# A change to a kernel

A Trainium2 kernel in raw Bass. Each change is traced through the code before it is run; then its result is given, and at the end why.

## The inputs

From the reference program:

~~~python
D_MODEL = 1024
BATCH = 1
SEQ = 256
DEPTH = 2
MEM_LEN = 256
CONV_CH = D_MODEL // 4
CONV_WIDTH = 31
CONV_PAD = (CONV_WIDTH - 1) // 2
DIFF_HEADS = 4
DIFF_W = D_MODEL // 2
DIFF_DV = DIFF_W // DIFF_HEADS
DIFF_DH = DIFF_DV // 2
DIFF_QK_W = DIFF_HEADS * 2 * DIFF_DH
MEM_HEADS = 4
MEM_W = D_MODEL // 4
MEM_DH = MEM_W // MEM_HEADS
MIX_W = CONV_CH + DIFF_W + MEM_W
IN_W = 2 * CONV_CH + 2 * DIFF_QK_W + DIFF_W + MEM_W
D_FF = 4 * D_MODEL
N_BUCKETS = 32
MAX_DISTANCE = 128
Q_BLOCK = 128
ALPHA = (2.0 * DEPTH) ** 0.25
BETA = (8.0 * DEPTH) ** -0.25
LN_EPS = 1e-5
DEPTH_2 = 1
CHUNK = 64
EPS = 1e-6
ATTN_HEADS = 16
HEAD_DIM = 64
Q_RANK = 256
KV_RANK = 128
IDX_HEADS = 16
IDX_DIM = 64
TOPK_MAX = 256
NUM_BUCKETS = 32
D_INNER = 2 * D_MODEL
SSD_HEADDIM = 64
SSD_HEADS = D_INNER // SSD_HEADDIM
SSD_GROUPS = 8
D_STATE = 128
CONV_W = 4
CONV_DIM = D_INNER + 2 * SSD_GROUPS * D_STATE
D_FF_2 = -(-8 * D_MODEL // (3 * 256)) * 256
IN_COLS = int(sum(IN_SIZES))
def setup_inputs(seed=0):
    out = dict(first_inputs(seed))
    for name, value in second_inputs(seed + 1).items():
        if name != "x":
            out[name + "_2"] = value
    return out
def setup_inputs(seed=0):
    import zlib
    import numpy as np
    out = dict(_drawn_inputs(seed))
    spreads = {}
    factors = {'conv_b': 7.12,
     'conv_ln_g': 8.0,
     'conv_ln_b': 8.0,
     'lambda_q1': 3.715,
     'lambda_k1': 3.048,
     'lambda_q2': 4.105,
     'lambda_k2': 4.213,
     'diff_norm_g': 8.0,
     'post_norm_mix_2': 3.797,
     'pre_norm_ffn_2': 2.833,
     'post_norm_ffn_2': 4.113,
     'q_norm_2': 5.859,
     'kv_norm_2': 8.0,
     'rel_bias_2': 4.253,
     'kidx_norm_2': 6.589,
     'conv_b_2': 8.0,
     'd_skip_2': 3.568,
     'ssd_norm_2': 4.002}
    for name, (base, spread) in spreads.items():
        noise = np.random.default_rng([zlib.crc32(name.encode()), seed]).standard_normal(out[name].shape)
        drawn = base * np.exp(spread * noise) if base else spread * noise
        out[name] = __import__('jax').numpy.asarray(drawn.astype(out[name].dtype))
    for name, factor in factors.items():
        out[name] = (out[name] * factor).astype(out[name].dtype)
    return out
~~~

## The kernel

This version passes the check below. Parts that the changes do not touch are left out, as marked.

~~~python
from contextlib import ExitStack
import numpy as np
import concourse.bass as bass
from concourse import mybir
ALU = mybir.AluOpType
ACT = mybir.ActivationFunctionType
F32 = mybir.dt.float32
I32 = mybir.dt.int32
X = mybir.AxisListType.X
P = 128
T = 256
TT = T // P
D = 1024
DC = D // P
DEPTH = 2
FF = 4 * D
FC = FF // P
# ... lines 18 to 22 left out
RING = 3
ACCS = 4
UCOLS = 512
UROWS = 8
LAYER_UNITS = 30
ADA_UP, ADA_DOWN = (1, 3, 5), (0, 2, 4)
LAYER_ACCS = 20
OUT_BANKS = (2, 3, 0, 1)
H, Q = T // 2, UCOLS // 2
UP_UNITS, DOWN_UNITS = FF // UCOLS, 2 * (FF // (UROWS * P))
FFN_UNITS = UP_UNITS + DOWN_UNITS
# ... lines 34 to 40 stand in the diff
SHARED_ROWS = {"emb_ln_g": (0, 8), "emb_ln_b": (8, 8), "ada_b_2": (16, 48), "pre_norm_mix_2": (64, 8),
               "post_norm_mix_2": (72, 8), "pre_norm_ffn_2": (80, 8), "post_norm_ffn_2": (88, 8),
               "q_norm_2": (96, 2), "kv_norm_2": (98, 1), "ssd_norm_2": (99, 16), "c_2": (115, 8)}
def layer_units():
    units = [("w_mem_kv", 0, 8, 0, 512)]
    units += [("w_in", 0, 8, c, min(UCOLS, 2304 - c)) for c in range(0, 2304, UCOLS)]
    units += [("w_out", 0, 8, c, UCOLS) for c in range(0, D, UCOLS)]
    ada = [("ada_w_2", 0, 8, j * UCOLS, UCOLS) for j in range(6)]
    for j in range(UP_UNITS):
        units += [("w_up", 0, 8, j * UCOLS, UCOLS)]
        if j in ADA_UP:
            units += [ada.pop(0)]
    for j in range(DOWN_UNITS):
        units += [("w_down", j // 2 * UROWS, 8, j % 2 * UCOLS, UCOLS)]
        if j in ADA_DOWN:
            units += [ada.pop(0)]
    assert len(units) == LAYER_UNITS
    return units
def ffn_positions():
    names = [u[0] for u in layer_units()]
    return ([n for n, name in enumerate(names) if name in ("w_up", "w_down")],
            [n for n, name in enumerate(names) if name == "ada_w_2"])
# ... lines 63 to 65 left out
HEADS2 = 16
# ... lines 67 to 77 left out
COL_Z, COL_XBC, COL_DT, COL_GA, COL_GB = 464, 2512, 6608, 6640, 7664
def block_units():
    def cols(name, first, n, kn=8):
        return [[(name, 0, kn, c, UCOLS, 0)] for c in range(first, first + n, UCOLS)]
    units = [[("w_in_2", 0, 8, 0, COL_Z, 0)], [("w_uq_2", 0, 2, 0, 2048, 0)], [("w_qidx_2", 0, 2, 0, 1024, 0)]]
# ... lines 83 to 91 left out
BLOCK_UNITS = block_units()
EARLY_BIAS = 3
BIAS_END = (2, 4, 6, 13, 15, 17, 19, 21)
def tail_units():
# ... lines 96 to 98 left out
    for n in range(first_z, len(BLOCK_UNITS)):
        name, k0, kn = BLOCK_UNITS[n][0][:3]
# ... lines 101 to 104 left out
TAIL = tail_units()
# ... lines 106 to 112 left out
    before = 16 * DEPTH * LAYER_UNITS // RING
# ... lines 114 to 125 left out
def build(nc, a, out, stop=None):
    with ExitStack() as ctx:
        def sb(name, shape, dt=F32):
            return ctx.enter_context(nc.sbuf_tensor(name, shape, dt))
        def sem(name):
            return ctx.enter_context(nc.semaphore(name))
        ring = sb("ring", [P, RING, UROWS, UCOLS])
        ident = sb("ident", [P, P])
        sumcol = sb("sumcol", [P, 1])
        ones = sb("ones", [P, 4, P])
        pcol = sb("pcol", [P, 5, P])
# ... lines 137 to 145 left out
        hid = sb("hid", [P, FC, T])
        big = sb("big", [P, 32, T])
        memT, bias1 = big[:, 0:8, :], big[:, 8:16, :]
# ... lines 149 to 151 left out
        small, kz = mid[:, 0:12, :], mid[:, 12:24, :].rearrange("p (j c) t -> p j c t", j=2)
        vm, qmT = small[:, 0:2, :], small[:, 2:4, :]
# ... lines 154 to 164 left out
        diff = sb("diff", [32, P])
        groups = sb("groups", [P, 4, HEADS2])
        tab2 = sb("tab2", [32, HEADS2])
        coef = sb("coef", [P, HEADS2])
# ... lines 169 to 200 left out
        bias2 = hid[:, :, :].rearrange("p (t h) s -> p t h s", t=TT)
        xtok2 = hid[:, 0:16, :].rearrange("p a b -> p (a b)").rearrange("p (t d) -> p t d", t=TT)
        ys = hid[:, 16:32, :]
# ... lines 204 to 210 left out
        otok = hid[:, 16:24, :].rearrange("p a b -> p (a b)").rearrange("p (t d) -> p t d", t=TT)
        mod = sb("mod", [P, DEPTH, 24])
        silc = sb("silc", [P, 2, DC])
# ... lines 214 to 220 stand in the diff
        oneh = hid[0:32, 28:30, :].rearrange("p a b -> p (a b)")
        tab1 = sb("tab1", [32, 4])
        bn = sb("bn", [P, TT, 2, 6])
        mv = sb("mv", [P, TT, 2])
# ... lines 225 to 231 stand in the diff
        ptb = ctx.enter_context(nc.psum_tensor("ptb", [P, 4, P], F32))
        pvw = ctx.enter_context(nc.psum_tensor("pvw", [P, 4, P], F32))
        pvb = pvw[:, 0:2, :]
# ... lines 235 to 237 left out
        def halves3(t, kn):
            return t.rearrange("p a b -> p (a b)")[:, 0:3 * kn * H].rearrange("p (i k t) -> p i k t", i=3, k=kn)
# ... lines 240 to 253 left out
        mix2 = hid[:, 0:8, :]
        smix = hid[:, 8:16, :].rearrange("p a b -> p (a b)").rearrange("p (i k t) -> p i k t", i=4, k=4)
        shid2 = [halves3(b, kn) for b, kn in ((hid[:, 0:6, :], 4), (hid[:, 6:12, :], 4), (hid[:, 24:29, :], 3))]
# ... lines 257 to 260 left out
        gain_diag = hid[:, 28:32, :].rearrange("p a (i n) -> p (a i) n", n=P)
        squared = ysq[:, 0, :]
        ssq, ssum, rdown = dtv[:, 0, 0:8].rearrange("p (t i) -> p t i", t=TT), dtv[:, 1, 0:TT], dtv[:, 1, TT:2 * TT]
        z4 = work[:, 0:8, :].rearrange("p (a b) t -> p a b t", a=2)
# ... lines 265 to 270 stand in the diff
        used = sem("used")
        filled = sem("filled")
        drained = sem("drained")
# ... lines 274 to 277 left out
        le_ready, zeroed = sem("le_ready"), sem("zeroed")
# ... lines 279 to 303 left out
        pos_in, consts2_in, adm_ready = sem("pos_in"), sem("consts2_in"), sem("adm_ready")
# ... lines 305 to 314 left out
        units = layer_units()
        block = ctx.enter_context(nc.Block())
        def rows_of(name, dram):
            return dram.rearrange("(r p) -> r p", p=P)
        SMALL_DMAS = len(LAYER_ROWS) + len(SHARED_ROWS) + 4
# ... lines 320 to 328 stand in the diff
            sp.dma_start(lam[:, :, 2:4], a["k_lam"]).then_inc(lam_in, 16)
            for i, name in enumerate(("lambda_q1", "lambda_k1", "lambda_q2", "lambda_k2")):
                sp.dma_start(lqk[:, i, :], a[name].rearrange("(o l) d -> o (l d)", o=1).broadcast_to([P, DEPTH * 64]))\
                    .then_inc(lam_in, 16)
            for name, (r, n) in SHARED_ROWS.items():
                src = a[name].rearrange("b (r p) -> (b r) p", p=P) if name == "c_2" else a[name].rearrange("(r p) -> r p", p=P)
                sp.dma_start(prow[r:r + n, 2, :], src).then_inc(small_in, 16)
            sp.dma_start(prow[:, 3, :], a["conv_w_2"].rearrange("t (c p) -> (t c) p", p=P)).then_inc(small_in, 16)
            sp.dma_start(prow[0:32, 4, :], a["conv_b_2"].rearrange("(c p) -> c p", p=P)).then_inc(small_in, 16)
            for j in range(2):
# ... lines 339 to 351 stand in the diff
                flat = ring[:, s].rearrange("p k n -> p (k n)")
                for name, k0, kn, c0, cn, at_col in parts:
                    if name == "w_uv_2":
                        sp.dma_start(flat[:, 0:1024].rearrange("p (h d) -> p h d", d=64),
                                     a[name].rearrange("h c d -> c h d")).then_inc(loaded[s], 16)
                        continue
                    src = a[name][k0 * P:(k0 + kn) * P, c0:c0 + cn].rearrange("(k p) n -> p k n", p=P)
                    dst = ring[:, s, 0:kn, at_col:at_col + cn] if cn <= UCOLS else flat[:, 0:kn * cn].rearrange("p (k n) -> p k n", n=cn)
                    sp.dma_start(dst, src).then_inc(loaded[s], 16)
            for n in range(2 * TT):
                h, t = n // 2, n % 2
                sp.wait_ge(out_ready, n + 1)
                sp.dma_start(out[0, t * P:(t + 1) * P, 512 * h:512 * h + 512], otok_h[:, t, h, :]).then_inc(stored, 16)
            sp.wait_ge(stored, 16 * 2 * TT)
        @block.gpsimd
        def _(pool):
            for dst, name in ((tri, "k_tri"), (lo, "k_lo"), (diff, "k_diff"), (tab2, "rel_bias_2")):
                pool.dma_start(dst[:, :], a[name]).then_inc(consts2_in, 16)
            pool.dma_start(groups[:, :, :], a["k_groups"]).then_inc(consts2_in, 16)
            for i, name in enumerate(("dt_bias_2", "a_log_2", "d_skip_2")):
                pool.dma_start(per_head[:, i, :], a[name].rearrange("(o h) -> o h", o=1).broadcast_to([P, SSD_HEADS]))\
                    .then_inc(consts2_in, 16)
            positions = a["positions_2"]
            for g in range(4):
                pool.dma_start(posk[32 * g:32 * g + 32, :], positions[:, 64 * g:64 * g + 64].broadcast_to([32, 64])).then_inc(pos_in, 16)
# ... lines 377 to 384 stand in the diff
                    first = h * P * 2 * T + T - 1 - t * P
                    src = strips[first:first + P * (2 * T - 1)].rearrange("(p j) -> p j", p=P)[:, 0:T]
                    pool.dma_start(bias1[:, h * TT + t, :], src).then_inc(bias_in, 16)
            for l in range(DEPTH):
# ... lines 389 to 391 left out
                for q in range(4):
                    a11, a12 = hid[:, 8 * q:8 * q + 4, 0:H], hid[:, 8 * q + 4:8 * q + 8, 0:H]
                    a21, a22 = hid[:, 8 * q:8 * q + 4, H:T], hid[:, 8 * q + 4:8 * q + 8, H:T]
# ... lines 395 to 419 left out
            for q, kn in enumerate((4, 4, 3)):
                c = 8 * q
                pool.wait_ge(hf_ready, min(4 * q + 4, FC2 // 2))
                token_sums2(44 + 4 * q, hid2[:, c:c + kn, 0:H], hid2[:, c + kn:c + 2 * kn, 0:H], hid2[:, c:c + kn, H:T],
                            hid2[:, c + kn:c + 2 * kn, H:T],
                            shid2[q][:, 0], shid2[q][:, 1], hid2[:, c:c + kn, H:T], shid2[q][:, 2])
        @block.scalar
        def _(act):
            steps = Steps(act, act_seq)
            act.sem_inc(drained, ACCS)
# ... lines 430 to 432 left out
            for name, (r, n) in LAYER_ROWS.items():
                if name == "conv_w":
                    src = a[name].rearrange("l t (c p) -> (t c) l p", p=P)
                else:
                    src = a[name].rearrange("l (r p) -> r l p", p=P)
                act.dma_start(prow[r:r + n, 0:DEPTH, :], src).then_inc(small_in, 16)
            bank = [0]
            def full():
                act.wait_ge(filled, bank[0] + 1)
                bank[0] += 1
                return acc[(bank[0] - 1) % ACCS]
            act.preload_act_table_set("natural_log_exp_and_others")
            for j in range(4):
                b = full()
                act.activation(memT[:, 2 * j:2 * j + 2, :], b[:, :, :], ACT.Copy).then_inc(drained, 1)
# ... lines 448 to 467 stand in the diff
                for i in range(2):
                    c = 2 * j + i
                    ins = act.activation(x[:, c, :], b[:, i, :], ACT.Identity, scale=pcol[:, 2, c:c + 1],
                                         bias=pcol[:, 2, 8 + c:9 + c])
                    ins.then_inc(drained if i else x_ready, 1)
# ... lines 473 to 478 left out
            def weights_back(i, n):
                act.wait_ge(t_full, l * STEPS + i + 1)
                act.activation(pt[:, i % 2, 0:n, :], ptb[:, 0:n, :], ACT.Copy).then_inc(pt_ready, 1)
            def output_back(i):
# ... lines 483 to 487 left out
                else:
                    ins = act.activation(dst, pvb[:, 0, :], ACT.Copy)
# ... lines 490 to 505 left out
            def statistics():
                for i in range(2):
                    act.activation(st[:, i, :], full()[:, 0, :], ACT.Copy).then_inc(drained, 1)
# ... lines 509 to 514 left out
            for l in range(DEPTH):
                bank[0] = 0
                def full():
                    act.wait_ge(filled, l * LAYER_ACCS + HEAD_ACCS + bank[0] + 1)
                    bank[0] += 1
# ... lines 520 to 531 stand in the diff
                    ins = biased(ca[:, i, :], b[:, i, :], i)
                ins.then_inc(drained, 1)
                b = full()
                for i in range(2):
                    ins = act.activation(ce[:, i, :], b[:, i, :], ACT.Exp, bias=lcol[:, i:i + 1], scale=-1.0)
                ins.then_inc(drained, 1)
                for j in range(2):
                    b = full()
                    for i in range(2):
                        ins = biased(qT[:, 2 * j + i, :], b[:, i, :], 4 + 2 * j + i)
                    ins.then_inc(drained, 1)
                for j in range(2):
                    b = full()
                    for i in range(2):
                        c = 2 * j + i
                        for m, half in enumerate((slice(0, 64), slice(64, 128))):
                            ins = act.activation(kz[half, m, c, :], b[half, i, :], ACT.Identity, bias=pc[half, 8 + c:9 + c])
                    ins.then_inc(drained, 1)
                for k in range(STEPS + 2):
                    slot(k)
                    if k < 2:
                        b = full()
                        act.activation(v[:, 2 * k:2 * k + 2, :], b[:, :, :], ACT.Copy).then_inc(drained, 1)
                    elif k < 4:
                        b = full()
                        biased(qmT[:, k - 2, :], b[:, 0, :], 14 + k).then_inc(drained, 1)
                    elif k in (4, 6, 8, 10):
                        h = (k - 4) // 2
                        b = full()
                        act.activation(rst[:, h % 2, :], b[:, 0, :], ACT.Ln, bias=LN_EPS).then_inc(drained, 1)
                        act.wait_ge(drained, l * LAYER_ACCS + HEAD_ACCS + ACCS + bank[0])
                        act.activation(rst[:, h % 2, :], rst[:, h % 2, :], ACT.Exp, scale=-0.5).then_inc(rms_ready, 1)
                    if k == 5:
                        b = full()
                        act.activation(cst[:, 0, :], b[:, 0, :], ACT.Copy).then_inc(drained, 1)
# ... lines 567 to 569 left out
                    if k == 7:
                        b = full()
                        act.activation(cst[:, 1, :], b[:, 0, :], ACT.Ln, bias=LN_EPS).then_inc(drained, 1)
                        act.wait_ge(drained, l * LAYER_ACCS + HEAD_ACCS + ACCS + bank[0])
# ... lines 574 to 593 left out
                def first_bank(g):
                    act.wait_ge(ma_full, GROUPS * l + g + 1)
                    act.wait_ge(mz_free, GROUPS * l + g + 1)
                    act.activation(m13, acc[2 * (1 - g % 2)][:, :, :], ACT.Copy).then_inc(ma_free, 1)
                def hidden(g):
# ... lines 599 to 603 left out
                    act.activation(hid[:, 4 * g:4 * g + 4, :], hid[:, 4 * g:4 * g + 4, :], ACT.Square).then_inc(h_ready, 1)
# ... lines 605 to 611 left out
                act.activation(mod[:, l:l + 1, :].rearrange("p o c -> p (o c)"),
                               ptb[:, 0, 0:24], ACT.Copy).then_inc(ada_back, 1)
# ... lines 614 to 622 left out
            def copied(dst, src, func=ACT.Copy, **more):
                act.activation(dst, src, func, **more).then_inc(drained, 1)
            def own_drain():
                act.wait_ge(drained, DONE + bank[0])
# ... lines 627 to 642 left out
            act.wait_ge(consts2_in, 16 * 8)
# ... lines 644 to 680 left out
            def output_back2(i):
                act.wait_ge(o_full, DEPTH * STEPS + i + 1)
                t, j = i // 8, i % 8
                act.activation(q2[:, 2 * j:2 * j + 2, t * P:(t + 1) * P], pvb[:, :, :], ACT.Copy).then_inc(o_drained, 1)
# ... lines 685 to 739 left out
            def first_bank2(k):
                act.wait_ge(ma_full, TAIL_G + k + 1)
                act.wait_ge(mz_free, TAIL_G + k + 1)
                act.activation(quads[:, 6:8, :], acc[2 * ((k + 1) % 2)][:, :, :], ACT.Copy).then_inc(ma_free, 1)
# ... lines 744 to 752 left out
            def square_z(k):
                act.wait_ge(zy_ready, k + 1)
                act.activation(hid[:, 4 * k:4 * k + 4, :], ys[:, 4 * k:4 * k + 4, :], ACT.Square).then_inc(zsq_ready, 1)
# ... lines 756 to 776 left out
            for j in range(4):
                act.wait_ge(xres_ready, 2 * j + 2)
                act.activation(hid[:, 8 + 2 * j:10 + 2 * j, :], x[:, 2 * j:2 * j + 2, :], ACT.Square).then_inc(xsq_ready, 1)
# ... lines 780 to 804 left out
        def _(dve):
            steps = Steps(dve, dve_seq)
            tt, ts, stt = dve.tensor_tensor, dve.tensor_scalar, dve.scalar_tensor_tensor
            dve.sem_inc(s_free, 2)
# ... lines 809 to 814 stand in the diff
            dve.memset(pre[:, :, :, :], 0.0)
            dve.wait_ge(x_in, 16)
            for t in range(TT):
# ... lines 818 to 820 left out
            for t in range(TT):
                ins = dve.bn_aggr(mv[:, t, :], bn[:, t, :, :].rearrange("p a b -> p (a b)"))
            ins.then_inc(xnorm, 1)
# ... lines 824 to 831 stand in the diff
            steps.sync()
            dve.tensor_reduce(le[:, 0, :, :], lpr[:, :, :].rearrange("p i (l d) -> p i l d", l=DEPTH), X, ALU.add)\
               .then_inc(le_ready, 1)
# ... lines 835 to 841 left out
            steps.link(tt(silc[:, 1, :], silc[:, 0, :], pcol[:, 2, 115:123], ALU.mult))
            def logits(i):
                dve.wait_ge(s_full, l * STEPS + i + 1)
                if i < DIFF_STEPS:
                    bias = bias1[:, i:i + 1, :].broadcast_to([P, 2, T])
# ... lines 847 to 852 left out
            def attention(i, diff=False):
# ... lines 854 to 865 left out
            def ada_sums(j):
                n = ADA_AT[j]
                dve.wait_ge(loaded[n % RING], 16 * (LAYER_UNITS // RING * l + n // RING + 1))
# ... lines 869 to 892 left out
            def normalise(drained_value):
                dve.wait_ge(drained, drained_value)
# ... lines 895 to 908 left out
            def weight_sums(u):
# ... lines 910 to 912 left out
                dve.wait_ge(loaded[n % RING], 16 * (LAYER_UNITS // RING * l + n // RING + 1))
# ... lines 914 to 931 left out
            def combine(g):
# ... lines 933 to 941 left out
                tt(pair01, m13[:, 0:1, :].broadcast_to([P, 2, T]), acc[2 * s + 1][:, :, :], ALU.add).then_inc(mb_free, 1)
                dve.wait_ge(mb_free, before + 3)
                dve.wait_ge(mc_full, before + 1)
                tt(pair23, pair01[:, 1:2, :].broadcast_to([P, 2, T]), scr[s][:, :, :], ALU.add).then_inc(c_step, 1)
# ... lines 946 to 951 left out
            dve.wait_ge(consts2_in, 16 * 8)
# ... lines 953 to 959 left out
            steps.link(dve.tensor_copy(postf[:, :], post[:, :]))
            for t in range(TT):
                steps.mark(ts(adm[:, t, :], posq, postf[:, t:t + 1], None, ALU.is_le))
# ... lines 963 to 980 stand in the diff
                steps.mark(ts(lcol[:, 0:2], pc[:, 2:4], -1.0, None, ALU.mult))
                steps.mark(ts(lcol[:, 2:6], pc[:, 12:16], lc[:, 1:2], None, ALU.mult))
                steps.sync()
                ts(lcol[:, 6:7], pc[:, 64:65], lc[:, 2:3], None, ALU.mult).then_inc(cur_ready, 1)
                dve.wait_ge(drained, done + 4)
# ... lines 986 to 990 left out
                for tap in range(1, TAPS):
                    for c in range(2):
                        steps.sync(1)
                        w = pc[:, 65 + 2 * tap + c:66 + 2 * tap + c]
                        ins = stt(cy[:, c, :], upad[:, c, tap:tap + T], w, cy[:, c, :], ALU.mult, ALU.add)
                        if tap == TAPS - 1 and c == 1:
# ... lines 997 to 1002 stand in the diff
                    if k >= 1:
                        attention(k - 1, k - 1 < DIFF_STEPS)
# ... lines 1005 to 1009 left out
                    if k == 5:
                        dve.wait_ge(drained, done + 14)
# ... lines 1012 to 1046 left out
            def bank_out(n):
                dve.wait_ge(drained, DONE + n)
            def times_rstd(dst, src, count):
                dve.wait_ge(rstd_ready, DEPTH + count)
                for j in range(4):
                    pair = slice(2 * j, 2 * j + 2)
                    tt(dst[:, pair, :], src[:, pair, :], over(stw[:, 1, :], 2), ALU.mult).then_inc(yn_ready, 1)
# ... lines 1054 to 1067 left out
            stt(kvn[:, :], kvki[:, 0, :], pcol[:, 2, 98:99], latr[0][:, 1, :], ALU.mult, ALU.mult).then_inc(lat_ready, 1)
            dve.wait_ge(lat_rstd, 2)
            for i in range(2):
                half = slice(64 * i, 64 * i + 64)
# ... lines 1072 to 1075 left out
            def conv2(b2, taps=range(TAPS2)):
                if taps[0] == 0:
                    bank_out(35 + b2)
                for tap in taps:
                    for i in range(2):
                        c = 2 * b2 + i
                        w = pcol[:, 3, 32 * tap + c:32 * tap + c + 1]
                        src = pre[:, b2 % 2, i, tap:tap + T]
# ... lines 1084 to 1108 left out
            def select(t):
# ... lines 1110 to 1112 left out
                src = isc
                for r in range(TOPK // 8):
# ... lines 1115 to 1117 left out
                    src = iwork
# ... lines 1119 to 1202 left out
            def unit_sums(m, t):
                n, k, kn, first, last = TAIL[m]
                w, base = ring[:, n % RING], TAIL_T + 4 * m
                b11, b12, b21, b22 = w[:, 0:kn, 0:Q], w[:, 0:kn, Q:], w[:, kn:2 * kn, 0:Q], w[:, kn:2 * kn, Q:]
                dve.wait_ge(loaded[n % RING], arrived(n))
                if m >= 2 and not TAIL[m - 2][4]:
                    dve.wait_ge(t_free, DEPTH * (DOWN_UNITS - 2) + long_units_before(m - 1))
                tt(t[:, 0, 0:kn], b12, b11, ALU.subtract).then_inc(t_ready, 1)
                tt(b12, b22, b12, ALU.subtract).then_inc(t_ready, 1)
                dve.wait_ge(t_ready, base + 1)
                tt(t[:, 1, 0:kn], b22, t[:, 0, 0:kn], ALU.subtract).then_inc(t_ready, 1)
                dve.wait_ge(t_ready, base + 3)
                tt(t[:, 2, 0:kn], b21, t[:, 1, 0:kn], ALU.subtract).then_inc(t_ready, 1)
            def combine2(k, c11, c12, c21, c22):
# ... lines 1217 to 1224 left out
                tt(flat[:, 2:4, :], flat[:, 1:2, :].broadcast_to([P, 2, T]), scr[s][:, :, :], ALU.add).then_inc(c_step, 1)
# ... lines 1226 to 1238 left out
            def combine2_tokens(k, h):
# ... lines 1240 to 1247 left out
                tt(flat[:, 2:4, :], flat[:, 1:2, :].broadcast_to([P, 2, T]), scr[s][:, :, :], ALU.add).then_inc(c_step, 1)
# ... lines 1249 to 1264 left out
            def gained(k):
                dve.wait_ge(zsq_ready, k + 1)
                for c in range(4 * k, 4 * k + 4):
                    ts(ys[:, c, :], ys[:, c, :], pcol[:, 2, 99 + c:100 + c], None, ALU.mult).then_inc(gy_ready, 1)
# ... lines 1269 to 1283 left out
            def mixed_half(h, i):
                c, half, v = 4 * h, slice(i * H, i * H + H), quads[:, 4 * i:4 * i + 2, :].rearrange("p s (a t) -> p (s a) t", t=H)
                n = 2 * h + i
                tt(v, v, sgb[:, c:c + 4, half], ALU.mult).then_inc(mix_step, 1)
                dve.wait_ge(mix_step, n + 1)
                tt(mix2[:, c:c + 4, half], v, ya[:, c:c + 4, half], ALU.add).then_inc(mix2_ready, 1)
# ... lines 1290 to 1333 left out
            for h in range(2):
                for t in range(TT):
                    dve.wait_ge(filled, HEAD_ACCS + DEPTH * LAYER_ACCS + 85 + 2 + 2 * h + t + 1)
                    dve.tensor_copy(otok_h[:, t, h, :], acc[(85 + 2 + 2 * h + t) % ACCS][:, :, :].rearrange("p a b -> p (a b)"))\
                       .then_inc(drained, 1)
# ... lines 1339 to 1370 left out
        def _(pe):
            bank = [0]
            units_done = [0]
            to_release = [0]
            def mm(dst, w, m, start, stop):
                ins = pe.matmul(dst, w, m, start=start, stop=stop, skip_group_check=True)
                if to_release[0] and not stop:
                    to_release[0] -= 1
                    ins.then_inc(used, 1)
                return ins
            def head_bank():
                b = acc[bank[0] % ACCS]
# ... lines 1383 to 1389 stand in the diff
                for i in range(2):
                    for t in range(TT):
# ... lines 1392 to 1413 stand in the diff
                for i in range(2):
                    for t in range(TT):
                        c = 2 * j + i
                        ins = pe.transpose(b[:, i, t * P:(t + 1) * P], xtok[:, t, c * P:(c + 1) * P], ident[:, :])
                ins.then_inc(filled, 1)
            def scores(i):
# ... lines 1420 to 1422 left out
                for j in range(2):
                    ins = pe.matmul(scr[i % 2][:, j, :], q[:, t * P:(t + 1) * P], kz[:, j, h, :], start=True, stop=True)
                ins.then_inc(s_full, 1)
            def transposes(i, pairs):
                pe.wait_ge(at_ready, l * STEPS + i + 1)
                pe.wait_ge(pt_ready, l * STEPS + i + 1)
                for j in range(pairs):
                    for kt in range(TT):
                        ins = pe.transpose(ptb[:, 2 * j + kt, :], at[:, i % 2, j, kt * P:(kt + 1) * P], ident[:, :])
# ... lines 1432 to 1457 left out
            def product(w, a, dst, first, last, written=None, tokens=False):
                kn = a.shape[1]
# ... lines 1460 to 1470 left out
            def seven(w, t, t_base, group, s, z, z_first, z_wait, a11, a12, a22, s_of, s_sem, s_base, order, first, last,
                      written=(None, None), a22_ready=None, tokens=False):
                kn = a11.shape[1]
                for m in order:
# ... lines 1475 to 1487 left out
                    elif m == "m6":
                        pe.wait_ge(t_ready, t_base + 3)
                        pe.wait_ge(s_sem, s_base + 3)
                        ins = product(t[:, 1, 0:kn], s_of[1], acc[2 * s + 1][:, 1, :], False, last, None, tokens)
                        if last:
                            ins.then_inc(mb_full, 1)
                    elif m == "m5":
# ... lines 1495 to 1498 left out
                        product(t[:, 0, 0:kn], s_of[0], scr[s][:, 1, :], first, last, None, tokens)
                    elif m == "m7":
                        pe.wait_ge(t_ready, t_base + 2)
                        pe.wait_ge(s_sem, s_base + 2)
                        ins = product(w[:, 0:kn, Q:], s_of[2], scr[s][:, 0, :], False, last, None, tokens)
                        if last:
                            ins.then_inc(mc_full, 1)
                    else:
# ... lines 1507 to 1509 left out
                        if z_wait:
                            pe.wait_ge(mz_free, group + 1)
# ... lines 1512 to 1518 stand in the diff
                done = l * LAYER_ACCS + HEAD_ACCS
                def free_bank():
                    pe.wait_ge(drained, done + bank[0] + 1)
                    bank[0] += 1
                    return acc[(bank[0] - 1) % ACCS]
                def ready(n):
                    pe.wait_ge(drained, done + ACCS + n)
                def next_unit():
                    n = units_done[0]
                    pe.wait_ge(loaded[n % RING], 16 * (LAYER_UNITS // RING * l + n // RING + 1))
                    units_done[0] += 1
                    return ring[:, n % RING]
                def features(w, tiles, moving, written=None):
                    for j in range(0, len(tiles), 2):
                        b = free_bank()
                        for i, c in enumerate(tiles[j:j + 2]):
                            for k in range(DC):
                                if written is not None and j == 0 and i == 0:
                                    pe.wait_ge(written[0], written[1] + k + 1)
                                ins = mm(b[:, i, :], w[:, k, c * P:(c + 1) * P], moving[:, k, :], k == 0, k == DC - 1)
                        ins.then_inc(filled, 1)
                def with_residual(t):
                    for c in range(DC):
                        mm(out_bank[t][c // 4][:, c % 4 * P:(c % 4 + 1) * P], y[:, c, t * P:(t + 1) * P], ident[:, :], c % 4 == 0, False)
                def token_tile(t, n, c):
# ... lines 1544 to 1546 left out
                    for i in range(2):
                        ins = mm(out_bank[t][i], mixed[:, c, t * P:(t + 1) * P], ws[i][:, c, :], False, c == 7)
                    if c == 7:
                        ins.then_inc(tok_full, 1)
                def features_back(t, i):
                    pe.wait_ge((ytok_low, ytok_high)[i], TT * l + t + 1)
                    if t:
                        pe.wait_ge((xlow_ready, xhigh_ready)[i], DC * l + 4)
# ... lines 1555 to 1570 stand in the diff
                for k in range(STEPS + 2):
                    if k == 0:
                        ready(8)
                    if k == 2:
                        ready(10)
                    if k == DIFF_STEPS - 1:
                        ready(12)
                    slot(k)
                    if k < 2:
                        if k == 0:
                            w = next_unit()
                        b = free_bank()
                        for kk in range(DC):
                            ins = mm(b[:, :, :], x[:, kk, k * P:(k + 1) * P], w[:, kk, :], kk == 0, kk == DC - 1)
                        ins.then_inc(filled, 1)
                        if k == 1:
                            to_release[0] += 1
                    elif k < 4:
                        if k == 2:
                            w = next_unit()
                        features(w, [k - 2], x)
                        if k == 3:
                            to_release[0] += 1
                    elif k in (4, 6, 8, 10):
# ... lines 1595 to 1597 left out
                        pe.matmul(b[:, 0, :], ones[:, 2, :], osq, start=True, stop=True).then_inc(filled, 1)
                    if k == 5:
# ... lines 1600 to 1603 left out
                        ins.then_inc(filled, 1)
                    if k == 7:
# ... lines 1606 to 1609 left out
                        ins.then_inc(filled, 1)
# ... lines 1611 to 1635 left out
                def statistics():
# ... lines 1637 to 1641 left out
                    last.then_inc(filled, 1)
                    ins.then_inc(filled, 1)
# ... lines 1644 to 1683 left out
            done = DEPTH * LAYER_ACCS + HEAD_ACCS
            def next_unit():
                n = units_done[0]
                pe.wait_ge(loaded[n % RING], arrived(n))
                units_done[0] += 1
                return ring[:, n % RING]
            def mean_squares(semaphore, first, per, src, chunks, which=0, col=0, b=None, last=True):
# ... lines 1691 to 1696 left out
                if last:
                    ins.then_inc(filled, 1)
                return b
            def mean_squares2(semaphore, first, per, src, chunks, which=0):
# ... lines 1701 to 1704 left out
            def bias_products(ci):
                pe.wait_ge(step_ready, ci + 1)
                for t in range(TT):
# ... lines 1708 to 1712 left out
                    ins.then_inc(filled, 1)
# ... lines 1714 to 1726 left out
            ins.then_inc(filled, 1)
# ... lines 1728 to 1731 left out
            ins.then_inc(filled, 1)
# ... lines 1733 to 1744 left out
            ins.then_inc(filled, 1)
            for n in (16, 8):
                w = next_unit().rearrange("p k n -> p (k n)")
                for j in range(0, n, 2):
# ... lines 1749 to 1753 left out
                    ins.then_inc(filled, 1)
# ... lines 1755 to 1780 left out
            for b2 in range(16):
# ... lines 1782 to 1798 left out
                ins.then_inc(filled, 1)
# ... lines 1800 to 1809 left out
            ins.then_inc(filled, 1)
# ... lines 1811 to 1813 left out
            for j in range(4):
                b = free_bank()
                for h in range(4 * j, 4 * j + 4):
                    half = 64 * (h % 2)
                    ins = mm(b[half:half + 64, h // 2 % 2, :], w[:, 64 * h:64 * h + 64], q2[:, h, :], True, True)
                ins.then_inc(filled, 1)
            to_release[0] += 1
            ready(55)
            for u in range(2):
# ... lines 1823 to 1826 left out
                if u == 0:
# ... lines 1828 to 1831 left out
                    mm(b[:, 1, 0:SSD_HEADS], tri[:, 0:P], da[:, 1, :], False, True).then_inc(filled, 1)
                else:
# ... lines 1834 to 1837 left out
                    ins.then_inc(filled, 1)
            pe.wait_ge(silu_done, 4)
            for t in range(TT):
                for j in range(4):
# ... lines 1842 to 1845 left out
                    ins.then_inc(filled, 1)
            def decay_products(g):
# ... lines 1848 to 1851 left out
                mm(flat[:, T:KEPT], xbc[:, 16 + g, P:T], xbc[:, 24 + g, P:T], True, True).then_inc(cb_full, 1)
# ... lines 1853 to 1861 left out
            for g in range(SSD_GROUPS):
# ... lines 1863 to 1873 left out
                for q in range(4):
                    h = 4 * g + q
                    half = slice(64 * (q % 2), 64 * (q % 2) + 64)
                    mm(b[half, q // 2, :], xtok2[:, 0, 64 * h:64 * h + 64], mat[:, g % 2, q, 0:T], True, False)
                    ins = mm(b[half, q // 2, P:T], xtok2[:, 1, 64 * h:64 * h + 64], mat[:, g % 2, q, T:KEPT], False, True)
                ins.then_inc(filled, 1)
            def tail_unit(m, t, a11, a12, a22, s_of, s_sem, s_base, order, written=(None, None), a22_ready=None, tokens=False):
                n, k, kn, first, last = TAIL[m]
# ... lines 1882 to 1907 left out
            for h in range(2):
# ... lines 1909 to 1912 left out
                ins.then_inc(filled, 1)
            banks = [[free_bank() for _ in range(TT)] for _ in range(2)]
            for c in range(DC):
                pe.wait_ge(xres_ready, c + 1)
                for t in range(TT):
                    flat = banks[c // 4][t][:, :, :].rearrange("p a b -> p (a b)")
                    ins = pe.transpose(flat[:, c % 4 * P:(c % 4 + 1) * P], x[:, c, t * P:(t + 1) * P], ident[:, :])
                    if c % 4 == 3:
                        ins.then_inc(filled, 1)
# ... lines 1922 to 1939 left out
def constants():
    rel = np.arange(-(T - 1), T + 1)
    half, exact = 16, 8
# ... lines 1943 to 1959 left out
    diff = np.zeros((32, 32), np.float32)
# ... lines 1961 to 1984 left out
~~~

## The check

Each version is built for the chip and then run in the instruction-level simulator with its race detector on. The run must end, and the outputs must be finite and agree with the reference within bounds. A version can fail by a data race, a semaphore race, a deadlock, NaN or inf, wrong values, a read of memory that it has not written, or a refusal by the build. The simulator fills memory that was never written with NaN and refuses most reads of bytes that still belong to an earlier tile.

## Change 1, to the kernel above

~~~diff
--- before.py
+++ after.py
@@ -34,7 +34,7 @@
 GROUPS = UP_UNITS + 2
 STEPS = 12
 DIFF_STEPS = 8
-HEAD_ACCS = 16
+HEAD_ACCS = 12
 LAYER_ROWS = {"b_in": (0, 18), "conv_b": (18, 2), "conv_ln_g": (20, 2), "conv_ln_b": (22, 2), "b_out": (24, 8),
               "ln1_g": (32, 8), "ln1_b": (40, 8), "ln2_g": (48, 8), "ln2_b": (56, 8), "diff_norm_g": (64, 1),
               "conv_w": (65, 62)}
@@ -214,7 +214,7 @@
         nm = sb("nm", [P, 2, 2])
         zz = sb("zz", [P, 2, 2])
         rz = sb("rz", [P, 2, 2])
-        prow = small[:, 0:3, :].rearrange("p a (b c) -> p (a b) c", c=P)
+        prow = hid[:, 18:21, :].rearrange("p a (b c) -> p (a b) c", c=P)
         lqk = hid[:, 24:26, :].rearrange("p a b -> p (a b)").rearrange("p (i d) -> p i d", i=4)
         lpr = hid[:, 26, :].rearrange("p (i d) -> p i d", i=2)
         le = sb("le", [P, 2, 2, DEPTH])
@@ -225,7 +225,7 @@
         rs0 = sb("rs0", [P, TT])
         xtok = hid[:, 0:8, :].rearrange("p a b -> p (a b)").rearrange("p (t d) -> p t d", t=TT)
         mtok = hid[:, 8:16, :].rearrange("p a b -> p (a b)").rearrange("p (t d) -> p t d", t=TT)
-        offs = hid[:, 16:24, :].rearrange("p a b -> p (a b)").rearrange("p (h j) -> p h j", h=4)
+        offs = hid[0:4, 16:18, :].rearrange("p a b -> p (a b)")
         strips = nc.dram_tensor("strips", (4 * P * 2 * T + T,), F32).ap()
         acc = [ctx.enter_context(nc.psum_tensor(f"acc{i}", [P, 2, T], F32)) for i in range(ACCS)]
         scr = [ctx.enter_context(nc.psum_tensor(f"scr{i}", [P, 2, T], F32)) for i in range(2)]
@@ -265,6 +265,7 @@
         ms = ptb[:, :, :].rearrange("p a b -> p (a b)")[:, 0:T]
         spare = pt[:, :, :, :].rearrange("p i a b -> p (i a b)").rearrange("p (s n) -> p s n", n=T)
         pair45, m13 = spare[:, 0:2, :], spare[:, 2:4, :]
+        ident_in = sem("ident_in")
         consts_in, x_in, mem_in, small_in, bias_out, bias_in = map(sem, (
             "consts_in", "x_in", "mem_in", "small_in", "bias_out", "bias_in"))
         loaded = [sem(f"loaded{i}") for i in range(RING)]
@@ -320,9 +321,17 @@
         @block.sync
         def _(sp):
             sp.sem_inc(used, RING)
+            def layer_unit(l, n):
+                name, k0, kn, c0, cn = units[n]
+                s = n % RING
+                sp.wait_ge(used, l * LAYER_UNITS + n + 1)
+                whole = a[name].rearrange("k (l n) -> l k n", l=DEPTH) if name == "ada_w_2" else a[name]
+                src = whole[l:l + 1, k0 * P:(k0 + kn) * P, c0:c0 + cn]
+                sp.dma_start(ring[:, s, 0:kn, 0:cn], src.rearrange("o (k p) n -> p (o k) n", p=P)).then_inc(loaded[s], 16)
+            sp.dma_start(ident[:, :], a["k_ident"]).then_inc(ident_in, 16)
+            sp.dma_start(mtok, a["mem"][0].rearrange("(t p) d -> p t d", p=P)).then_inc(mem_in, 16)
+            layer_unit(0, 0)
             sp.dma_start(xtok, a["x"][0].rearrange("(t p) d -> p t d", p=P)).then_inc(x_in, 16)
-            sp.dma_start(mtok, a["mem"][0].rearrange("(t p) d -> p t d", p=P)).then_inc(mem_in, 16)
-            sp.dma_start(ident[:, :], a["k_ident"]).then_inc(consts_in, 16)
             sp.dma_start(ones[:, :, :], a["k_ones"]).then_inc(consts_in, 16)
             sp.dma_start(oneh, a["k_onehot"]).then_inc(consts_in, 16)
             sp.dma_start(tab1[:, :], a["rel_bias"]).then_inc(consts_in, 16)
@@ -339,13 +348,8 @@
                 sp.dma_start(prow[32:33, 4, 64 * j:64 * j + 64], a["kidx_norm_2"].rearrange("(o d) -> o d", o=1))\
                     .then_inc(small_in, 16)
             for l in range(DEPTH):
-                for n, (name, k0, kn, c0, cn) in enumerate(units):
-                    s = n % RING
-                    sp.wait_ge(used, l * LAYER_UNITS + n + 1)
-                    whole = a[name].rearrange("k (l n) -> l k n", l=DEPTH) if name == "ada_w_2" else a[name]
-                    src = whole[l:l + 1, k0 * P:(k0 + kn) * P, c0:c0 + cn]
-                    sp.dma_start(ring[:, s, 0:kn, 0:cn], src.rearrange("o (k p) n -> p (o k) n", p=P))\
-                        .then_inc(loaded[s], 16)
+                for n in range(l == 0, LAYER_UNITS):
+                    layer_unit(l, n)
             for n, parts in enumerate(BLOCK_UNITS):
                 s = n % RING
                 sp.wait_ge(used, DEPTH * LAYER_UNITS + n + 1)
@@ -377,8 +381,9 @@
             pool.dma_start(posq, positions.broadcast_to([P, T])).then_inc(pos_in, 16)
             for t in range(TT):
                 pool.dma_start(post[:, t:t + 1], positions[:, t * P:(t + 1) * P].rearrange("o p -> p o")).then_inc(pos_in, 16)
-            pool.wait_ge(drained, ACCS + 8)
-            pool.dma_start(strips[0:4 * P * 2 * T].rearrange("(h p j) -> p h j", p=P, h=4), offs).then_inc(bias_out, 16)
+            pool.wait_ge(drained, ACCS + 7)
+            pool.dma_start(strips[0:4 * P * 2 * T].rearrange("(h p j) -> h p j", p=P, h=4),
+                           offs.unsqueeze(1).broadcast_to([4, P, 2 * T])).then_inc(bias_out, 16)
             pool.wait_ge(bias_out, 16)
             for h in range(4):
                 for t in range(TT):
@@ -448,20 +453,27 @@
             act.wait_ge(xnorm, 1)
             steps.link(act.activation(rs0[:, :], mv[:, :, 1], ACT.Ln, bias=LN_EPS))
             act.activation(rs0[:, :], rs0[:, :], ACT.Exp, scale=-0.5).then_inc(xnorm_exp, 1)
-            for h in range(4):
-                b = full()
-                act.activation(offs[:, h, :], b[:, :, :], ACT.Copy).then_inc(drained, 1)
+            act.wait_ge(zeroed, 2)
+            b = full()
+            for j, half in enumerate((slice(0, 64), slice(64, 128))):
+                ins = act.activation(kz[half, j, 4:6, :], b[half, :, :], ACT.Copy)
+            ins.then_inc(drained, 1)
+            b = full()
+            act.activation(vm, b[:, :, :], ACT.Copy).then_inc(drained, 1)
+            b = full()
+            act.activation(offs, b[0:4, :, :].rearrange("p a b -> p (a b)"), ACT.Copy).then_inc(drained, 1)
             act.wait_ge(lam_in, 16 * 5)
             act.wait_ge(le_ready, 1)
             act.activation(le[:, 1, :, :], le[:, 0, :, :], ACT.Exp).then_inc(lam_exp, 1)
             b = full()
             act.activation(pcol[:, 0:2, 0:127], b[:, :, 0:127], ACT.Copy).then_inc(drained, 1)
-            for i, n in ((2, 123), (3, 128), (4, 33)):
-                b = full()
-                if i == 4:
-                    act.activation(coef[:, :], b[:, 1, 0:HEADS2], ACT.Copy)
-                act.activation(pcol[:, i, 0:n], b[:, 0, 0:n], ACT.Copy).then_inc(drained, 1)
-            act.wait_ge(drained, ACCS + 10)
+            b = full()
+            act.activation(pcol[:, 2, 0:123], b[:, 0, 0:123], ACT.Copy).then_inc(drained, 1)
+            b = full()
+            act.activation(coef[:, :], b[:, 1, 64:64 + HEADS2], ACT.Copy)
+            act.activation(pcol[:, 4, 0:33], b[:, 1, 0:33], ACT.Copy)
+            act.activation(pcol[:, 3, :], b[:, 0, 0:P], ACT.Copy).then_inc(drained, 1)
+            act.wait_ge(drained, ACCS + 9)
             act.activation(silc[:, 0, :], pcol[:, 2, 115:123], ACT.Exp, scale=-1.0).then_inc(silc_exp, 1)
             for j in range(4):
                 b = full()
@@ -520,12 +532,15 @@
                     return acc[(bank[0] - 1) % ACCS]
                 def biased(dst, src, col):
                     return act.activation(dst, src, ACT.Identity, bias=pc[:, col:col + 1])
-                b = full()
-                for j, half in enumerate((slice(0, 64), slice(64, 128))):
-                    ins = act.activation(kz[half, j, 4:6, :], b[half, :, :], ACT.Copy)
-                ins.then_inc(drained, 1)
-                b = full()
-                act.activation(vm, b[:, :, :], ACT.Copy).then_inc(drained, 1)
+                if l == 0:
+                    bank[0] = 2
+                else:
+                    b = full()
+                    for j, half in enumerate((slice(0, 64), slice(64, 128))):
+                        ins = act.activation(kz[half, j, 4:6, :], b[half, :, :], ACT.Copy)
+                    ins.then_inc(drained, 1)
+                    b = full()
+                    act.activation(vm, b[:, :, :], ACT.Copy).then_inc(drained, 1)
                 act.wait_ge(cur_ready, l + 1)
                 b = full()
                 for i in range(2):
@@ -809,6 +824,8 @@
             dve.sem_inc(mb_free, 2)
             dve.sem_inc(mc_free, 2)
             dve.sem_inc(mz_free, 1)
+            dve.memset(kz[64:128, 0, :, :], 0.0).then_inc(zeroed, 1)
+            dve.memset(kz[0:64, 1, :, :], 0.0).then_inc(zeroed, 1)
             steps.mark(dve.memset(upad[:, :, :], 0.0))
             dve.memset(sumcol[:, :], 1.0)
             dve.memset(kiz[:, :, :], 0.0)
@@ -824,8 +841,6 @@
             dve.wait_ge(xnorm_exp, 1)
             for t in range(TT):
                 ts(xtok[:, t, :], xtok[:, t, :], mv[:, t, 0:1], rs0[:, t:t + 1], ALU.subtract, ALU.mult).then_inc(xtok_ready, 1)
-            dve.memset(kz[64:128, 0, :, :], 0.0).then_inc(zeroed, 1)
-            dve.memset(kz[0:64, 1, :, :], 0.0).then_inc(zeroed, 1)
             dve.wait_ge(lam_in, 16 * 5)
             for i in range(2):
                 steps.mark(tt(lpr[:, i, :], lqk[:, 2 * i, :], lqk[:, 2 * i + 1, :], ALU.mult))
@@ -963,18 +978,17 @@
             for i in range(2):
                 half = slice(64 * i, 64 * i + 64)
                 steps.mark(dve.tensor_copy(dskip[half, :], per_head[half, 2, :].rearrange("p (c i) -> p c i", i=2)[:, :, i]))
-            dve.wait_ge(drained, ACCS + 12)
+            dve.wait_ge(drained, ACCS + 10)
             tt(blk[:, :, :], groups[:, :, :], coef[:, :].unsqueeze(1).broadcast_to([P, 4, HEADS2]), ALU.mult).then_inc(blk_ready, 1)
             def bias_steps(ci):
                 if ci >= EARLY_BIAS:
                     dve.wait_ge(filled, HEAD_ACCS + DEPTH * LAYER_ACCS + BIAS_END[ci - EARLY_BIAS])
                 tt(steps_of[ci % 3], over(posqf[:, :], 8), thr[:, 8 * ci:8 * ci + 8].unsqueeze(2).broadcast_to([P, 8, T]),
                    ALU.is_le).then_inc(step_ready, 1)
-            dve.wait_ge(bias_in, 16 * 8)
             for l in range(DEPTH):
                 done = l * LAYER_ACCS + HEAD_ACCS + ACCS
                 dve.wait_ge(x_ready, DC * l + 4)
-                dve.wait_ge(drained, done - 0)
+                dve.wait_ge(drained, done + (0 if l else 2))
                 steps.mark(dve.tensor_copy(pc[:, 0:127], pcol[:, l:l + 1, 0:127].rearrange("p o c -> p (o c)")))
                 steps.mark(dve.tensor_copy(lc[:, :], lam[:, l:l + 1, :].rearrange("p o c -> p (o c)")))
                 steps.sync()
@@ -997,6 +1011,8 @@
                             ins.then_inc(conv_done, 1)
                         else:
                             steps.mark(ins)
+                if l == 0:
+                    dve.wait_ge(bias_in, 16 * 8)
                 for k in range(STEPS + 1):
                     if k < STEPS:
                         logits(k)
@@ -1383,7 +1399,7 @@
                 pe.wait_ge(drained, bank[0] + 1)
                 bank[0] += 1
                 return b
-            pe.wait_ge(consts_in, 16 * 4)
+            pe.wait_ge(ident_in, 16)
             pe.wait_ge(mem_in, 16)
             for j in range(4):
                 b = head_bank()
@@ -1392,22 +1408,36 @@
                         c = 2 * j + i
                         ins = pe.transpose(b[:, i, t * P:(t + 1) * P], mtok[:, t, c * P:(c + 1) * P], ident[:, :])
                 ins.then_inc(filled, 1)
-            for h in range(4):
-                b = head_bank()
-                pe.matmul(b[:, :, :], tab1[:, h:h + 1].broadcast_to([32, P]), oneh, start=True, stop=True)\
-                  .then_inc(filled, 1)
+            def memory_unit(w, bank_of):
+                b = bank_of()
+                for i in range(2):
+                    for k in range(DC):
+                        ins = mm(b[:, i, :], w[:, k, i * P:(i + 1) * P], memT[:, k, :], k == 0, k == DC - 1)
+                ins.then_inc(filled, 1)
+                b = bank_of()
+                for t in range(TT):
+                    for k in range(DC):
+                        ins = mm(b[:, t, :], memT[:, k, t * P:(t + 1) * P], w[:, k, 256:512], k == 0, k == DC - 1)
+                ins.then_inc(filled, 1)
+                to_release[0] += 1
+            pe.wait_ge(loaded[0], 16)
+            pe.wait_ge(drained, ACCS + 4)
+            memory_unit(ring[:, 0], head_bank)
+            pe.wait_ge(consts_in, 16 * 3)
+            b = head_bank()
+            pe.matmul(b[0:4, :, :], tab1[:, :], oneh, start=True, stop=True).then_inc(filled, 1)
             pe.wait_ge(small_in, 16 * SMALL_DMAS)
             b = head_bank()
             for i in range(2):
                 ins = pe.transpose(b[:, i, 0:127], prow[0:127, i, :], ident[0:127, 0:127])
             ins.then_inc(filled, 1)
-            for i, n in ((2, 123), (3, 128), (4, 33)):
-                b = head_bank()
-                ins = pe.transpose(b[:, 0, 0:n], prow[0:n, i, :], ident[0:n, 0:n])
-                if i == 4:
-                    pe.wait_ge(consts2_in, 16 * 8)
-                    ins = pe.matmul(b[:, 1, 0:HEADS2], diff[:, :], tab2[:, :], start=True, stop=True)
-                ins.then_inc(filled, 1)
+            b = head_bank()
+            pe.transpose(b[:, 0, 0:123], prow[0:123, 2, :], ident[0:123, 0:123]).then_inc(filled, 1)
+            b = head_bank()
+            pe.transpose(b[:, 0, 0:P], prow[:, 3, :], ident[:, :])
+            pe.transpose(b[:, 1, 0:33], prow[0:33, 4, :], ident[0:33, 0:33])
+            pe.wait_ge(consts2_in, 16 * 8)
+            pe.matmul(b[:, 1, 64:64 + HEADS2], diff[:, :], tab2[:, :], start=True, stop=True).then_inc(filled, 1)
             pe.wait_ge(xtok_ready, TT)
             for j in range(4):
                 b = head_bank()
@@ -1512,7 +1542,6 @@
                         ins = product(t[:, 2, 0:kn], a22, z, z_first, last, None, tokens)
                         ins.then_inc(mz_full if last else t_free, 1)
             usual, opening = ("m1", "m3", "m2", "m6", "m5", "m7", "m4"), ("m1", "m2", "m4", "m5", "m7", "m6", "m3")
-            pe.wait_ge(zeroed, 2)
             for l in range(DEPTH):
                 bank[0] = 0
                 units_done[0] = 0
@@ -1555,16 +1584,12 @@
                     for c in range(4):
                         ins = pe.transpose((back_low, back_high)[i][:, c * P:(c + 1) * P], ytok[:, t, i, c * P:(c + 1) * P], ident[:, :])
                     ins.then_inc((back_low_full, back_high_full)[i], 1)
-                w = next_unit()
-                features(w, [0, 1], memT)
-                b = free_bank()
-                for t in range(TT):
-                    for k in range(DC):
-                        ins = mm(b[:, t, :], memT[:, k, t * P:(t + 1) * P], w[:, k, 256:512], k == 0, k == DC - 1)
-                ins.then_inc(filled, 1)
-                to_release[0] += 1
+                if l == 0:
+                    bank[0], units_done[0] = 2, 1
+                else:
+                    memory_unit(next_unit(), free_bank)
                 pe.wait_ge(x_ready, DC * l + 4)
-                ready(0)
+                ready(0 if l else 2)
                 for _ in range(3):
                     features(next_unit(), [0, 1, 2, 3], x)
                     to_release[0] += 1
~~~

### Trace

1. The diff, hunk by hunk.
- `HEAD_ACCS` goes from 16 to 12.
- `prow` moves from `small[:, 0:3]` to `hid[:, 18:21]`.
- `offs` becomes `hid[0:4, 16:18]`, shape [4, 512].
- `ident_in` is a new semaphore.
- SP: `layer_unit` is added. `ident`, `mem` and unit 0 go before `x`, and `consts_in` now receives three DMAs.
- Pool: the wait becomes `ACCS + 7`, and the strips DMA takes a broadcast of four rows.
- ACT head: the layer 0 memory K/V copies come in, one bias bank replaces four, and columns 3 and 4 share a bank.
- ACT layer: layer 0 starts at bank 2.
- DVE: the `kz` memsets move to the start, the `coef` wait becomes `ACCS + 10`, the layer wait becomes `done + 2` at layer 0, and the `bias_in` wait moves below the convolution.
- PE: `memory_unit` is added, the bias matmul is four rows high, packed transposes are used, the `zeroed` wait is removed, and `ready(2)` is used at layer 0.

2. Head bank count. PE fills memT 4, memory unit 2, bias 1, layer columns 1, column 2 1, columns 3/4 1, and x 4, which makes 14. ACT drains the same 14 in that order. Layer 0 sets `bank[0] = 2`, so its first bank number is 12 + 2 = 14. `acc[2]` follows, and 14 % 4 = 2. ACT waits for `filled` at 12 + 2 + 1 = 15. PE `free_bank` waits for `drained` at 15, which is the initial 4 plus 11 drains, so head bank 10, the previous user of `acc[2]`, is empty. Layer 1 starts at 12 + 20 = 32 with both sides aligned. The constant 12 is consistent.

3. Intermediate drain values. memT is ready at ACCS+4, and PE waits for exactly that before `memory_unit`. K is +5, V +6, offs +7, pcol 0:2 +8, pcol 2 +9, and pcol 3/4 with coef +10. Pool waits for +7, the SiLU exponential for +9, and `tt(blk...)` for +10. Each is the right drain. The `coef` copy carries no increment, but it sits before the incrementing copy in ACT's strict FIFO.

4. Does layer 0 read x or pcol too early? `done` in the DVE is 16, so its wait is 18 = ACCS + 14, which is all head banks. PE `ready(2)` is 12 + 4 + 2 = 18, and `x_ready` at 4 covers the other half of each pair. Both close.

5. The aliases in `hid`. xtok has 0:8, mtok 8:16, offs 16:18, prow 18:21, lqk 24:26, lpr 26 and oneh 28:30, all disjoint. `prow` needs five 128-column groups and three 256-column slices give six. `vm = small[:, 0:2]` is now written in the head, and `prow` no longer lies there, so in-flight small DMAs cannot hit it.

6. The removed PE wait on `zeroed`. ACT executes `act.wait_ge(zeroed, 2)` before it writes `kz[half, j, 4:6, :]`, then increments `drained`. PE reads `kz` only after much higher `drained` values. The zero halves reach PE through that chain. The memsets are now early in the DVE stream and depend on nothing from ACT, so no cycle arises.

7. Ring and release. Unit 0 needs `used` at 1, and `sp.sem_inc(used, RING)` supplies 3. PE waits for `loaded[0]` at 16. `memory_unit` leaves one release pending. The head then uses `pe.transpose` and `pe.matmul`, not `mm`, so the release fires in layer 0's first `features`. Unit 3 waits for `used` at 4, while units 1 and 2 need only 2 and 3. Layer 0 sets `units_done[0] = 1`, so the next unit is 1. No deadlock.

8. New PE operands. `tab1[:, :]` is [32, 4] and `oneh` is [32, 512], giving 4 rows by 512 fp32, exactly one bank. `b[:, 1, 0:33]` and `b[:, 1, 64:80]` are disjoint. Each start clears written bits, not data, and the Trainium skill's PSUM page says bytes outside the output keep their data. In `memory_unit` the second accumulation opens after the first has closed, so its partial sum is not lost.

9. The strips DMA. Formerly `offs` was [P, 4, 512] and the destination view `"(h p j) -> p h j"` was [128, 4, 512]. Now the source is `offs.unsqueeze(1).broadcast_to([4, P, 2 * T])`, order h, p, j, shape [4, 128, 512]. The destination is now `rearrange("(h p j) -> h p j", p=P, h=4)`, shape [4, 128, 512]. Are these the same traversal? Yes: 262,144 elements on each side, both in order h, p, j.

10. Run it by 512-element rows. Source row r holds head r // 128. Destination row r is h = r // 128, p = r % 128. Row 0: head 0 to (p 0, h 0), right. Row 1: head 0 to (p 1, h 0), right. Row 128: head 1 to (p 0, h 1), right. Row 511: head 3 to (p 127, h 3), right. So strip h, line p receives head h's bias, whatever p is.

11. Does a later line undo it? Pool reads `first = h * P * 2 * T + T - 1 - t * P` with p stepping 511 elements, which still expects head h throughout strip h. `logits` takes that `bias1` for the first eight steps of both layers. Nothing undoes it. All lines are written, so no NaN arises from this.

12. Could the build refuse first? The Trainium skill's DMA page describes measured copies whose two sides have differently split dimensions, and takes the engine count from each side separately, so unequal leading dimensions are no hardware bar. No printed line shows a shape comparison in the builder. Refusal stays the main alternative.

13. The moved `bias_in` wait still precedes `logits(0)` at layer 0, and 16 * 8 matches eight loads. It also guarantees the read of `offs` has ended before layer 0's FFN rewrites `hid`.

14. Weighing. Counts, aliases and semaphores close. An error in the strips DMA would put finite but wrong relative biases into both layers' attention on every schedule. Wrong values are expected, with a builder shape refusal next in likelihood.

Verdict before the run: it gives wrong values (chance of passing: 6 in 100).

### Result

The version passed the check. It also gave the right result on a Trainium2 chip.

## Why change 1 passed

A near version failed with a data race:

~~~text
RaceCondition: Single-core race (core 0)
READ(x) without proper synchronization with prior op WRITE(x) which is Activation instruction #36, but this READ is only synchronized with Activation instructions through #35.
Prior Instruction I-521 : ACT Activation out=[dt.float32@x_set+1792:[[2048, 128], [1, 256]]] in=[dt.float32@acc1_set+256:[[512, 128], [1, 256]], dt.float32@pcol_set+271:[[640, 128], [1, 1]], dt.float32@pcol_set+263:[[640, 128], [1, 1]], 0] func=ActivationFunctionType.Identity  update:S[drained]++1
[cut]
~~~

From that version to this one:

~~~diff
--- before.py
+++ after.py
@@ -989,5 +989,5 @@
                 done = l * LAYER_ACCS + HEAD_ACCS + ACCS
                 dve.wait_ge(x_ready, DC * l + 4)
-                dve.wait_ge(drained, done - 0)
+                dve.wait_ge(drained, done + (0 if l else 2))
                 steps.mark(dve.tensor_copy(pc[:, 0:127], pcol[:, l:l + 1, 0:127].rearrange("p o c -> p (o c)")))
                 steps.mark(dve.tensor_copy(lc[:, :], lam[:, l:l + 1, :].rearrange("p o c -> p (o c)")))
@@ -1590,5 +1590,5 @@
                     memory_unit(next_unit(), free_bank)
                 pe.wait_ge(x_ready, DC * l + 4)
-                ready(0)
+                ready(0 if l else 2)
                 for _ in range(3):
                     features(next_unit(), [0, 1, 2, 3], x)
~~~

The near version broke at the hand-over of `x` to layer 0. The head now has 14 drains: memT 4, memory K/V 2, bias 1, columns 3, x 4. With `HEAD_ACCS` at 12, layer 0's first two banks are filled inside the head.

In each x pair the first copy increments `x_ready` and the second increments `drained`. So `x_ready` at 4 covers chunk 6, and chunk 7 is covered only by `drained` at 4 + 14 = 18. `ready(0 if l else 2)` waits for 12 + 4 + 2 = 18.

The near version's `ready(0)` stopped at 16. Its message names I-521, the Activation write at `x_set+1792` (7 * 256, chunk 7) from `acc1` (bank 13 % 4), with `update:S[drained]++1`. The read was ordered only through #35, likely the chunk 6 copy. The cut message does not name the reader; it is likely the first `features(..., x)` matmul on PE. Before the change the head had 16 drains, and `ready(0)` gave 20, which covered all of them.

The rule comes from the code and the message: a wait covers a write if it reaches the increment of that write, or that of a later copy on the same engine, as with `coef`, or an increment that another engine makes after its own wait for the write, as with `zeroed`; `ready(0)` reached none of these for chunk 7. Simulator and chip both passed this version. The DVE wait also gained 2, but no run shows it was needed for this pair.

The trace in hindsight. The forecast was wrong. Step 14 expected wrong values, though `rearrange("(h p j) -> h p j", p=P, h=4)` and `offs.unsqueeze(1).broadcast_to([4, P, 2 * T])` are in the same order. The shapes are as printed, [4, 128, 512] on both sides.

The printed code shows that `rel_bias` is absent from `factors`, unlike `rel_bias_2`, and gives no size for it. That should have lowered the certainty of step 14. The result refutes the forecast of a check failure. Step 12's builder refusal did not occur either. Its support was also misread: the Trainium skill's DMA page takes one engine count that divides the slowest dimension of both sides, not a count from each side separately, and the differently split copies it mentions are runs on another chip that timed out, so they do not show that such a copy works.

Step 4 reached the decisive 18 correctly but passed over it in two lines, without naming chunk 7 as the only one the old count would expose. The recounts in steps 2, 3 and 7 hold.

To carry over. When work moves from a loop's first trip into the prologue, recount what each base-plus-offset wait reaches, down to the last write it guards. Do not call a DMA certain to fail the check until the order of both its sides, its pairing rule and the size of the data's effect are known.
